# A change to a kernel

A Trainium2 kernel in Tile. Each change is traced through the code before it is run; then its result is given, and at the end why.

## The inputs

From the reference program:

~~~python
D_MODEL = 1024
BATCH = 1
SEQ = 2048
DEPTH = 1
N_HEADS = 16
HEAD_DIM = D_MODEL // N_HEADS
N_MIXERS = 2
CHUNK = 64
LEFT_CHUNKS = 8
BAND = (LEFT_CHUNKS + 1) * CHUNK
REL_CLIP = 128
N_REL = (CHUNK - 1) + REL_CLIP + 1
Q_BLOCK = 128
D_FF = int(math.ceil(D_MODEL * 8 / 3 / 256) * 256)
N_A_LAYERS = (DEPTH + N_MIXERS - 1) // N_MIXERS
RMS_EPS = 1e-6
kernel_name = "hybrid_chunkattn_stickbreak_trunk"
_drawn_inputs = setup_inputs
def setup_inputs(seed: int = 0) -> dict:
    key = jax.random.key(seed)
    ks = jax.random.split(key, 12)
    d, f = D_MODEL, D_FF
    nrm = lambda k, shape, fan: jax.random.normal(k, shape, jnp.float32) * (fan ** -0.5)
    gain = lambda k: 1.0 + 0.02 * jax.random.normal(k, (DEPTH, d), jnp.float32)
    return {
        "x": jax.random.normal(ks[0], (BATCH, SEQ, d), jnp.float32),
        "g_pre_mix": gain(ks[1]),
        "g_post_mix": gain(ks[2]),
        "w_qkv": nrm(ks[3], (DEPTH, d, 3 * d), d),
        "w_o": nrm(ks[4], (DEPTH, d, d), d),
        "rel_bias": 0.5 * jax.random.normal(ks[5], (N_A_LAYERS, N_HEADS, N_REL), jnp.float32),
        "g_pre_ffn": gain(ks[6]),
        "g_post_ffn": gain(ks[7]),
        "w_gate": nrm(ks[8], (DEPTH, d, f), d),
        "w_up": nrm(ks[9], (DEPTH, d, f), d),
        "w_down": nrm(ks[10], (DEPTH, f, d), f),
    }
def setup_inputs(seed=0):
    import zlib
    import numpy as np
    out = dict(_drawn_inputs(seed))
    spreads = {}
    factors = {'g_post_mix': 3.414, 'g_pre_ffn': 3.305, 'g_post_ffn': 4.957}
    for name, (base, spread) in spreads.items():
        noise = np.random.default_rng([zlib.crc32(name.encode()), seed]).standard_normal(out[name].shape)
        drawn = base * np.exp(spread * noise) if base else spread * noise
        out[name] = __import__('jax').numpy.asarray(drawn.astype(out[name].dtype))
    for name, factor in factors.items():
        out[name] = (out[name] * factor).astype(out[name].dtype)
    return out
~~~

## The kernel

This version passes the check below. Parts that the changes do not touch are left out, as marked.

~~~python
# ... lines 1 to 3 stand in the diff
from concourse import mybir
from concourse._compat import with_exitstack
from concourse.masks import make_identity
F32 = mybir.dt.float32
F32R = mybir.dt.float32r
AF = mybir.ActivationFunctionType
ALU = mybir.AluOpType
PSUM = bass.MemoryType.PSUM
DRAM = bass.MemoryType.DRAM
P = 128
D = 1024
SEQ = 2048
NH = 16
NPAIR = NH // 2
DFF = 2816
KT = D // P
HALF = 512
GROUP = 2 * HALF
NG = SEQ // GROUP
NF = DFF // P
# ... lines 24 to 26 left out
EPS = 1e-6
BIG = 1.0e38
C512 = 0.216
C256 = 0.110
QK_COST = 2 * KT * 3 * C512
V_COST = 4 * KT * 3 * C256
@with_exitstack
def trunk(
    ctx: ExitStack,
    tc: tile.TileContext,
    x: bass.AP,
    gains: bass.AP,
    w_a: bass.AP,
    w_o: bass.AP,
    rel_bias: bass.AP,
    w_gu: bass.AP,
    w_d: bass.AP,
    out: bass.AP,
):
    nc = tc.nc
    pe, act, dve, pool, sp = nc.tensor, nc.scalar, nc.vector, nc.gpsimd, nc.sync
    const = ctx.enter_context(tc.tile_pool(name="const", bufs=1))
    dram = ctx.enter_context(tc.tile_pool(name="dram", bufs=1, space=DRAM))
    wp = ctx.enter_context(tc.tile_pool(name="wp", bufs=2))
    hp = ctx.enter_context(tc.tile_pool(name="hp", bufs=2))
    xp = ctx.enter_context(tc.tile_pool(name="xp", bufs=2))
    ps = ctx.enter_context(tc.tile_pool(name="ps", bufs=2, space=PSUM))
    ident = const.tile([P, P], F32, name="ident")
    make_identity(nc, ident)
    neg_half = const.tile([P, 1], F32, name="neg_half")
    dve.memset(neg_half, -0.5)
    ones = const.tile([P, P], F32, name="ones")
    dve.memset(ones, 1.0)
    gt = const.tile([P, 4, KT], F32, name="gt")
    sp.dma_start(gt, gains)
    PRE_MIX, POST_MIX, PRE_FFN, POST_FFN = range(4)
    x1_d = [dram.tile([P, KT, HALF], F32, name=f"x1_{i}") for i in range(2 * NG)]
# ... lines 64 to 70 stand in the diff
        dve.memset(ext, 0.0)
        sp.dma_start(ext[:, 64 : 64 + N_REL], rel_bias)
        dve.tensor_copy(
            ext[:, 64 + N_REL :],
            ext[:, 63 + N_REL : 64 + N_REL].to_broadcast([NH, EXT - 64 - N_REL]),
        )
        sp.dma_start(ext_d, ext)
    plan = []
    for g in range(NG):
        plan += [w_a[n] for n in range(3 * NPAIR // 2)]
        plan += [w_o[c] for c in range(4)] * 2
    for g in range(NG):
        for c in range(NF // 2):
            plan += [w_gu[2 * c], w_gu[2 * c + 1], w_d[c]]
    ready = []
    def fetch():
        n = len(ready)
        if n == len(plan):
            return
        hi = wp.tile([P, 2048], F32R, tag="whi", name=f"whi_{n}")
        lo = wp.tile([P, 2048], F32R, tag="wlo", name=f"wlo_{n}")
        for c in range(2):
            s = slice(c * 1024, c * 1024 + 1024)
            raw = wp.tile([P, 1024], F32, tag="raw", name=f"raw_{n}_{c}", bufs=1)
            sp.dma_start(raw, plan[n][:, s])
            act.activation(hi[:, s], raw, AF.Copy)
            dve.tensor_tensor(lo[:, s], raw, hi[:, s].bitcast(F32), op=ALU.subtract)
        ready.append((hi, lo))
    taken = [0]
    def take(kk, ahead=True):
        n = taken[0]
        taken[0] += 1
        if len(ready) == n:
            fetch()
        if ahead:
            fetch()
        return tuple(w.rearrange("p (k c) -> p k c", k=kk) for w in ready[n])
    def products(pt, a_hi, a_lo, b_hi, b_lo, first, last):
# ... lines 109 to 188 stand in the diff
    ats = {}
    qs, ks, vs, bias = {}, {}, {}, {}
    def bias_tile(h):
        t = phase["ap"].tile([P, 640], F32, tag="bias", name=f"bias{h}", bufs=3)
        e = ext_d[h : h + 1, 0:1]
        sp.dma_start(t, bass.AP(tensor=e.tensor, offset=e.offset, ap=[[1, P], [1, 640]]))
        pool.memset(t[0:64, 0:64], -BIG)
        pool.memset(t[64:128, 576:640], -BIG)
        return t
    def v_job(g, s, j, whi, wlo):
        ap, ht = phase["ap"], hts[s]
        if s == 0 and g > 0:
            v = ap.tile([P, 4, 256], F32, tag="v", name=f"vh_{g}_{j}", bufs=5)
            sp.dma_start(v, vhist_d[g - 1][j])
            vs[g, -1, j] = v
        v = ap.tile([P, 4, 256], F32, tag="v", name=f"v_{g}_{s}_{j}", bufs=5)
        for t2 in range(2):
            pt = ps.tile([P, 2, 256], F32, tag="mm", name="pv_")
            for u in range(2):
                c = slice((2 * t2 + u) * P, (2 * t2 + u) * P + P)
                for k in range(KT):
                    products(
                        pt[:, u, :], ht[:, 0, k, c], ht[:, 1, k, c], whi[:, k, :], wlo[:, k, :],
                        k == 0, k == KT - 1,
                    )
                    yield 3 * C256
            act.activation(v[:, 2 * t2 : 2 * t2 + 2, :], pt, AF.Copy)
# ... lines 216 to 228 stand in the diff
            for k in range(KT):
                products(
# ... lines 231 to 260 stand in the diff
        def __init__(self, g, s, p):
            self.g, self.s, self.p = g, s, p
            self.prev = (g, s) != (0, 0)
            self.sc = {}
            self.pT = None
        def blocks(self, ib):
            if not self.prev:
                return [(r, r) for r in range(ib + 1)]
            return [(r, 4 - ib + r if r <= ib else r - 1 - ib) for r in range(5)]
        def scores(self, ib):
            g, s, p = self.g, self.s, self.p
            ap = phase["ap"]
            if (g, p, "bias") not in bias:
                bias[g, p, "bias"] = [bias_tile(2 * p + h) for h in range(2)]
            q, kk = qs[g, s, p], ks[g, p]
            low, cols = heads[0], slice(ib * P, ib * P + P)
            if self.prev:
                n, k0 = 640, s * HALF + ib * P
                cuts = [(P, 512, 768), (768, 1024, 1408)]
            else:
                n, k0 = (ib + 1) * P, HALF
                cuts = [(0, n), (512, 512 + n)]
            st = phase["psa"].tile([P, 3 * HALF], F32, tag="S", name="st", bufs=1)
            for h in range(2):
                c0 = cuts[h][0]
                for a, b in zip(cuts[h][:-1], cuts[h][1:]):
                    key = slice(k0 + a - c0, k0 + b - c0)
                    pe.matmul(st[:, a:b], q[:, h, cols], kk[:, h, key], start=True, stop=False)
                    pe.matmul(st[:, a:b], q[low, 2 + h, cols], kk[low, h, key], start=False, stop=True)
            for h in range(2):
                c0 = cuts[h][0]
                sc = scratch("sc")
                nmax = ap.tile([P, 1], F32, tag="nmax", name="nmax", bufs=4)
                rows = ap.tile([P, 2], F32, tag="rows", name="rows", bufs=4)
# ... lines 295 to 308 left out
        def transposed(self, ib, fill):
            if self.pT is None:
                t = xp.tile([P, 10 * HALF], F32, tag="big", name="pT", bufs=1)
                self.pT = t.rearrange("p (h r q) -> p h r q", h=2, r=5)
            cols = slice(ib * P, ib * P + P)
            sc = [self.sc.pop((ib, h)) for h in range(2)]
            blocks = self.blocks(ib)
            for h in range(2):
                part = blocks[:4]
                tt = phase["psa"].tile([P, 4, P], F32, tag="tt", name="tt", bufs=2)
                for u, (r, b) in enumerate(part):
                    pe.transpose(tt[:, u, :], sc[h][:, b * P : b * P + P], ident)
                dst = self.pT[:, h, 0 : len(part), cols]
                if h == 0:
                    dve.tensor_copy(dst, tt[:, : len(part), :])
                else:
                    act.activation(dst, tt[:, : len(part), :], AF.Copy)
            fill()
            if self.prev:
                r, b = blocks[4]
                tt = phase["psa"].tile([P, 4, P], F32, tag="tt", name="tt", bufs=2)
                for h in range(2):
                    pe.transpose(tt[:, h, :], sc[h][:, b * P : b * P + P], ident)
                dve.tensor_copy(self.pT[:, :, 4, cols], tt[:, 0:2, :])
        def output(self):
            g, s, p = self.g, self.s, self.p
            j = p // 2
            cur = vs[g, s, j]
            before = (vs[g, 0, j] if s else vs.get((g, -1, j))) if self.prev else None
            terms = [(0, cur, 0, 0, HALF)]
            for r in range(1, 5 if self.prev else 4):
                if self.prev:
                    terms.append((r, before, r - 1, 0, r * P))
                if r < 4:
                    terms.append((r, cur, r, r * P, HALF))
            po = phase["psa"].tile([P, HALF], F32, tag="po", name="po", bufs=1)
            for n, (r, v, kb, c0, c1) in enumerate(terms):
                for h in range(2):
                    c = (p % 2) * P + h * 64
                    pe.matmul(
                        po[heads[h], c0:c1], v[:, kb, c : c + 64], self.pT[:, h, r, c0:c1],
                        start=n == 0, stop=n == len(terms) - 1,
                    )
            if p < NPAIR - 1:
                ot = xp.tile([P, HALF], F32, tag="io", name="ot", bufs=3)
                dve.tensor_copy(ot, po)
                sp.dma_start(attn_d[2 * g + s][p], ot)
            else:
                at = ats[g, s]
                act.activation(at[:, 0, p, :], po, AF.Copy)
# ... lines 359 to 492 stand in the diff
                    said.add(("qk", g, s, p))
                if p % 2 == 0:
                    vw = take(KT)
                    for s in range(2):
# ... lines 497 to 577 stand in the diff
    ctx.enter_context(tc.manual_schedule(engines={mybir.EngineType.PE}))
    phase["ap"] = stack_a.enter_context(tc.tile_pool(name="ap", bufs=2))
    phase["psa"] = stack_a.enter_context(tc.tile_pool(name="psa", bufs=2, space=PSUM))
    work = dense()
    spent = [0.0]
    owed = [0.0]
    def fill(t):
        owed[0] += t
        while owed[0] > 0:
            c = next(work)
            if c is None:
                owed[0] = 0.0
# ... lines 590 to 603 stand in the diff
        for p in range(NPAIR):
            seq = []
            if p == 0:
                seq = [("qk", 1), ("v", 1)]
            else:
                seq = [("qk", 0), ("qk", 1)] + ([("v", 0), ("v", 1)] if p % 2 == 0 else [])
            for kind, s in seq:
                total += QK_COST if kind == "qk" else V_COST
                i = 2 * p + s
                due.append((4 * i - 1.4 if kind == "qk" else 4 * i + 4, total))
        slots = 8 * NPAIR
        for t in range(-1, slots):
            left = [(c - spent[0]) / max(d - t, 0.5) for d, c in due if c > spent[0]]
            rate = max(left + [3.8])
            if t + 1 < slots:
                job = jobs[(t + 1) // 4]
                until(("qk", g, job.s, job.p))
                job.scores((t + 1) % 4)
            fill(0.25 * rate)
            if t > 0 and t % 4 == 0:
                jobs[t // 4 - 1].output()
                i = t // 4 - 1
                fill(0.2 * rate)
# ... lines 627 to 641 stand in the diff
    import numpy as np
    a = {k: np.asarray(v) for k, v in inputs.items()}
    def rows(w):
        return np.transpose(w.reshape(-1, P, w.shape[1]), (1, 0, 2))
    wqkv, wo, wg, wu, wd = (rows(a[n][0]) for n in ("w_qkv", "w_o", "w_gate", "w_up", "w_down"))
    slabs = []
    for p in range(NPAIR):
        slabs.append(
            np.concatenate([wqkv[:, :, P * p : P * p + P], wqkv[:, :, D + P * p : D + P * p + P]], axis=2)
        )
        if p % 2 == 0:
            c = 2 * D + P * p
            slabs.append(wqkv[:, :, c : c + 256])
    gu = [
        np.concatenate([wg[:, :, P * f : P * f + P], wu[:, :, P * f : P * f + P]], axis=2) for f in range(NF)
    ]
    gains = np.stack([a[n][0] for n in ("g_pre_mix", "g_post_mix", "g_pre_ffn", "g_post_ffn")])
    return {
        "x": np.transpose(a["x"].reshape(SEQ // HALF, HALF, KT, P), (0, 3, 2, 1)),
        "gains": np.transpose(gains.reshape(4, KT, P), (2, 0, 1)),
# ... lines 662 to 665 left out
        "w_d": np.stack([wd[:, 2 * c : 2 * c + 2, :].reshape(P, 2048) for c in range(NF // 2)]),
    }
def kernel(**inputs):
    import numpy as np
    import concourse.bacc as bacc
    from concourse.bass_utils import run_bass_kernel_spmd
# ... lines 672 to 674 left out
    for name in _INS:
        v = np.ascontiguousarray(laid[name])
        arrays[f"in_{name}"] = v
        args.append(nc.dram_tensor(f"in_{name}", v.shape, mybir.dt.from_np(v.dtype), kind="ExternalInput").ap())
# ... lines 679 to 684 left out
~~~

## The check

Each version is built for the chip and then run in the instruction-level simulator with its race detector on. The run must end, and the outputs must be finite and agree with the reference within bounds. A version can fail by a data race, a semaphore race, a deadlock, NaN or inf, wrong values, a read of memory that it has not written, or a refusal by the build. The simulator fills memory that was never written with NaN and refuses most reads of bytes that still belong to an earlier tile. Tile gives a tile its slot at its first write; tiles of one tag take their slots in the order in which the code first writes them, while other ready work may be reordered; a deadlock over slots is found when the kernel is built.

## Change 1, to the kernel above

~~~diff
--- before.py
+++ after.py
@@ -1,3 +1,4 @@
+from collections import deque
 from contextlib import ExitStack
 import concourse.bass as bass
 import concourse.tile as tile
@@ -64,7 +65,7 @@
     attn_d = [[dram.tile([P, HALF], F32, name=f"attn_{p}_{i}") for p in range(NPAIR)] for i in range(2 * NG)]
     khist_d = [[dram.tile([P, 2, HALF], F32, name=f"kh_{p}_{g}") for p in range(NPAIR)] for g in range(NG - 1)]
     vhist_d = [[dram.tile([P, 4, 256], F32, name=f"vh_{j}_{g}") for j in range(NPAIR // 2)] for g in range(NG - 1)]
-    n_bounce = [0]
+    n_bounce, n_ht = [0], [0]
     ext_d = dram.tile([NH, EXT], F32, name="ext_d")
     with tc.tile_pool(name="extp", bufs=1) as extp:
         ext = extp.tile([NH, EXT], F32, name="ext")
@@ -109,80 +110,131 @@
         pe.matmul(pt, a_hi, b_hi, start=first, stop=False)
         pe.matmul(pt, a_hi, b_lo, start=False, stop=False)
         pe.matmul(pt, a_lo, b_hi, start=False, stop=last)
+    later = deque()
+    credit = [0.0]
+    def tick(w):
+        credit[0] += w
+        while later and credit[0] >= later[0][0]:
+            cost, step = later.popleft()
+            credit[0] -= cost
+            step()
+        if not later:
+            credit[0] = 0.0
+    def drain():
+        while later:
+            later.popleft()[1]()
+    def pause(w):
+        return [(w, lambda: None)]
     def scratch(name):
         return xp.tile([P, 640], F32, tag="sc", name=name, bufs=4)
     def add_square(src, total, first, eng):
         if first:
             act.activation(total, src, AF.Square)
             return
-        sq = scratch("sq")[:, :HALF]
+        sq = scratch("sq")[:, : src.shape[-1]]
         act.activation(sq, src, AF.Square)
         eng.tensor_tensor(total, total, sq, op=ALU.add)
-    def rstd_rows(total, dst, near=False):
-        pt = ps.tile([P, 4, P], F32, tag="mm", name="pssq")
-        for b in range(4):
-            pe.transpose(pt[:, b, :], total[:, b * P : b * P + P], ident)
-        m = const.tile([P, 4], F32, tag="ms", name="ms", bufs=2)
-        dve.reduce_sum(m, pt, axis=mybir.AxisListType.X)
-        dve.tensor_scalar(m, m, 1.0 / D, EPS, op0=ALU.mult, op1=ALU.add)
-        r = const.tile([P, 4], F32, tag="rs", name="rs", bufs=2)
-        pool.tensor_tensor(r, m, neg_half.to_broadcast([P, 4]), op=ALU.pow)
-        if near:
+    def rstd_steps(total, dst, near=False, keep=None):
+        nb = total.shape[-1] // P
+        r = {}
+        def by_token():
+            pt = ps.tile([P, 4, P], F32, tag="mm", name="pssq")
+            for b in range(nb):
+                pe.transpose(pt[:, b, :], total[:, b * P : b * P + P], ident)
+            m = const.tile([P, 4], F32, tag="ms", name="ms", bufs=2)
+            dve.reduce_sum(m[:, :nb], pt[:, :nb, :], axis=mybir.AxisListType.X)
+            dve.tensor_scalar(m[:, :nb], m[:, :nb], 1.0 / D, EPS, op0=ALU.mult, op1=ALU.add)
+            r[0] = const.tile([P, 4], F32, tag="rs", name="rs", bufs=2) if keep is None else keep
+            pool.tensor_tensor(r[0][:, :nb], m[:, :nb], neg_half.to_broadcast([P, nb]), op=ALU.pow)
+            if near:
+                return
+            d = dram.tile([4, P], F32, name=f"rstd_{n_bounce[0]}")
+            n_bounce[0] += 1
+            sp.dma_start(d.rearrange("b t -> t b"), r[0])
+            e = d[0:1, 0:1]
+            sp.dma_start(dst, bass.AP(tensor=e.tensor, offset=e.offset, ap=[[0, P], [1, HALF]]))
+        def spread():
             diag = scratch("diag")[:, :HALF].rearrange("p (b t) -> p b t", b=4)
             pt = ps.tile([P, 4, P], F32, tag="mm", name="prs")
-            for b in range(4):
-                dve.tensor_scalar(diag[:, b, :], ident, r[:, b : b + 1], 1.0, op0=ALU.mult, op1=ALU.mult)
+            for b in range(nb):
+                dve.tensor_scalar(diag[:, b, :], ident, r[0][:, b : b + 1], 1.0, op0=ALU.mult, op1=ALU.mult)
                 pe.matmul(pt[:, b, :], ones, diag[:, b, :], start=True, stop=True)
-            act.activation(dst, pt.rearrange("p b t -> p (b t)"), AF.Copy)
-            return
-        d = dram.tile([4, P], F32, name=f"rstd_{n_bounce[0]}")
-        n_bounce[0] += 1
-        sp.dma_start(d.rearrange("b t -> t b"), r)
-        e = d[0:1, 0:1]
-        sp.dma_start(dst, bass.AP(tensor=e.tensor, offset=e.offset, ap=[[0, P], [1, HALF]]))
+            act.activation(dst, pt[:, :nb, :].rearrange("p b t -> p (b t)"), AF.Copy)
+        return [(1.0, by_token)] + (pause(4.0) + [(1.0, spread)] if near else [])
     class Prep:
-        def __init__(self, src, gain):
-            self.src, self.gain = src, gain
-        def load(self, eng=None):
+        def __init__(self, s, src, gain):
+            self.s, self.src, self.gain = s, src, gain
+        def buffer(self):
             t = xp.tile([P, 10 * HALF], F32, tag="big", name="prep", bufs=1)
             self.t = t.rearrange("p (k c) -> p k c", k=10)
-            for k in range(KT):
-                sp.dma_start(self.t[:, k, :], self.src[:, k, :])
-                add_square(self.t[:, k, :], self.t[:, 8, :], k == 0, eng or pool)
+            self.total, self.r = self.t[:, 8, :], self.t[:, 9, :]
+        def load(self, eng=None, w=2.0):
+            def one(k):
+                def go():
+                    if k == 0:
+                        self.buffer()
+                    sp.dma_start(self.t[:, k, :], self.src[:, k, :])
+                    add_square(self.t[:, k, :], self.total, k == 0, eng or pool)
+                return w, go
+            return [one(k) for k in range(KT)]
         def rstd(self, near=False):
-            rstd_rows(self.t[:, 8, :], self.t[:, 9, :], near)
+            return [(0.0, lambda: later.extendleft(reversed(rstd_steps(self.total, self.r, near))))]
+        def load_only(self):
+            def one(k):
+                def go():
+                    if k == 0:
+                        t = self.r
+                        self.buffer()
+                        self.r = t
+                    sp.dma_start(self.t[:, k, :], self.src[:, k, :])
+                return 1.0, go
+            return [one(k) for k in range(KT)]
         def norm(self):
-            for k in range(KT):
-                h = self.t[:, k, :]
-                dve.scalar_tensor_tensor(
-                    h, h, gt[:, self.gain, k : k + 1], self.t[:, 9, :], op0=ALU.mult, op1=ALU.mult
-                )
-        def split(self, name):
-            ht = hp.tile([P, 2, KT, HALF], F32R, tag="ht", name=name)
-            for k in range(KT):
-                h = self.t[:, k, :]
-                act.activation(ht[:, 0, k, :], h, AF.Copy)
-                dve.tensor_tensor(ht[:, 1, k, :], h, ht[:, 0, k, :].bitcast(F32), op=ALU.subtract)
-            return ht
+            def one(k):
+                def go():
+                    h = self.t[:, k, :]
+                    dve.scalar_tensor_tensor(
+                        h, h, gt[:, self.gain, k : k + 1], self.r, op0=ALU.mult, op1=ALU.mult
+                    )
+                return 1.0, go
+            return [one(k) for k in range(KT)]
+        def split(self, w=1.0):
+            def one(k):
+                def go():
+                    if k == 0:
+                        self.ht = ht_tile(self.s)
+                        hts[self.s] = self.ht
+                    h = self.t[:, k, :]
+                    act.activation(self.ht[:, 0, k, :], h, AF.Copy)
+                    dve.tensor_tensor(
+                        self.ht[:, 1, k, :], h, self.ht[:, 0, k, :].bitcast(F32), op=ALU.subtract
+                    )
+                return w, go
+            return [one(k) for k in range(KT)]
+    def ht_tile(s):
+        n_ht[0] += 1
+        return hp.tile([P, 2, KT, HALF], F32R, tag=f"ht{s}", name=f"ht_{n_ht[0]}", bufs=1)
     class Post:
-        def __init__(self, y, nrm, gain, res, dst, first=0):
-            self.first = first
-            self.y, self.gain, self.res, self.dst = y, gain, res, dst
-            self.total = nrm
+        def __init__(self, y, total, gain, res, dst):
+            self.y, self.total, self.gain, self.res, self.dst = y, total, gain, res, dst
         def square(self, dt, src, eng=None):
             add_square(src, self.total, dt == 0, eng or pool)
         def rstd(self, near=False):
-            rstd_rows(self.total, self.total, near)
-        def write(self, eng=None):
-            for dt in range(KT):
-                y = self.y[self.first + dt]
-                io = xp.tile([P, HALF], F32, tag="io", name="res", bufs=3)
-                sp.dma_start(io, self.res[:, dt, :])
-                dve.scalar_tensor_tensor(
-                    y, y, gt[:, self.gain, dt : dt + 1], self.total, op0=ALU.mult, op1=ALU.mult
-                )
-                (eng or pool).tensor_tensor(io, io, y, op=ALU.add)
-                sp.dma_start(self.dst[:, dt, :], io)
+            return rstd_steps(self.total, self.total, near)
+        def write(self, w=2.0, eng=None):
+            def one(dt):
+                def go():
+                    y = self.y[dt]
+                    n = y.shape[-1]
+                    io = xp.tile([P, HALF], F32, tag="io", name="res", bufs=3)[:, :n]
+                    sp.dma_start(io, self.res[:, dt, :])
+                    dve.scalar_tensor_tensor(
+                        y, y, gt[:, self.gain, dt : dt + 1], self.total, op0=ALU.mult, op1=ALU.mult
+                    )
+                    (eng or pool).tensor_tensor(io, io, y, op=ALU.add)
+                    sp.dma_start(self.dst[:, dt, :], io)
+                return w, go
+            return [one(dt) for dt in range(KT)]
     heads = (slice(0, 64), slice(64, 128))
     phase = {}
     hts = {}
@@ -216,13 +268,8 @@
         vs[g, s, j] = v
         if s == 1 and g + 1 < NG:
             sp.dma_start(vhist_d[g][j], v)
-    def qk_job(g, s, p, whi, wlo, start=None, middle=None, end=None):
-        if start:
-            start()
-        ap, ht = phase["ap"], hts[s]
-        q = ap.tile([P, 4, HALF], F32R, tag="q", name=f"q_{g}_{s}_{p}", bufs=2)
-        here = slice((s + 1) * HALF, (s + 2) * HALF)
-        a, b = heads
+    def qk_job(g, s, p, whi, wlo):
+        ht = hts[s]
         for which in range(2):
             pt = ps.tile([P, HALF], F32, tag="mm", name="pqk")
             c = slice(which * P, which * P + P)
@@ -231,30 +278,30 @@
                     pt, whi[:, k, c], wlo[:, k, c], ht[:, 0, k, :], ht[:, 1, k, :], k == 0, k == KT - 1
                 )
                 yield 3 * C512
-                if which == 0 and k == KT // 2 and middle:
-                    middle()
-            if which == 1 and end:
-                end()
             t = xp.tile([P, HALF], F32, tag="io", name="t", bufs=3)
             act.activation(t, pt, AF.Copy, scale=(0.125, 1.0)[which])
-            if which == 0:
-                for h, own in enumerate(heads):
-                    act.activation(q[a, h, :], t[own, :], AF.Copy)
-                    dve.tensor_tensor(q[a, 2 + h, :], t[own, :], q[a, h, :].bitcast(F32), op=ALU.subtract)
-                    pool.tensor_scalar(q[b, h, :], t[own, :], 1.0, 1.0, op0=ALU.mult, op1=ALU.mult)
-            else:
-                if s == 0:
-                    kk = ap.tile([P, 2, 3 * HALF], F32R, tag="k", name=f"k_{g}_{p}", bufs=2)
-                    ks[g, p] = kk
-                    if g > 0:
-                        sp.dma_start(kk[:, :, 0:HALF].bitcast(F32), khist_d[g - 1][p])
-                kk = ks[g, p]
-                for h, own in enumerate(heads):
-                    act.activation(kk[a, h, here], t[own, :], AF.Copy)
-                    dve.tensor_tensor(
-                        kk[b, h, here], t[own, :], kk[a, h, here].bitcast(F32), op=ALU.subtract
-                    )
-        qs[g, s, p] = q
+            keep_qk(g, s, p, which, t)
+    def keep_qk(g, s, p, which, t):
+        ap = phase["ap"]
+        a, b = heads
+        if which == 0:
+            q = ap.tile([P, 4, HALF], F32R, tag="q", name=f"q_{g}_{s}_{p}", bufs=2)
+            qs[g, s, p] = q
+            for h, own in enumerate(heads):
+                act.activation(q[a, h, :], t[own, :], AF.Copy)
+                dve.tensor_tensor(q[a, 2 + h, :], t[own, :], q[a, h, :].bitcast(F32), op=ALU.subtract)
+                pool.tensor_scalar(q[b, h, :], t[own, :], 1.0, 1.0, op0=ALU.mult, op1=ALU.mult)
+            return
+        here = slice((s + 1) * HALF, (s + 2) * HALF)
+        if s == 0:
+            kk = ap.tile([P, 2, 3 * HALF], F32R, tag="k", name=f"k_{g}_{p}", bufs=2)
+            ks[g, p] = kk
+            if g > 0:
+                sp.dma_start(kk[:, :, 0:HALF].bitcast(F32), khist_d[g - 1][p])
+        kk = ks[g, p]
+        for h, own in enumerate(heads):
+            act.activation(kk[a, h, here], t[own, :], AF.Copy)
+            dve.tensor_tensor(kk[b, h, here], t[own, :], kk[a, h, here].bitcast(F32), op=ALU.subtract)
         if s == 1 and g + 1 < NG:
             sp.dma_start(khist_d[g][p], kk[:, :, here].bitcast(F32))
     class Attend:
@@ -359,134 +406,188 @@
                 dve.tensor_tensor(at[:, 1, p, :], po, at[:, 0, p, :].bitcast(F32), op=ALU.subtract)
             said.add(("pv", g, s, p))
     def gather(g, s):
-        at = hp.tile([P, 2, KT, HALF], F32R, tag="ht", name=f"at_{g}_{s}")
+        at = ht_tile(s)
         for p in range(NPAIR - 1):
             a = xp.tile([P, HALF], F32, tag="io", name="al", bufs=3)
             sp.dma_start(a, attn_d[2 * g + s][p])
             act.activation(at[:, 0, p, :], a, AF.Copy)
             dve.tensor_tensor(at[:, 1, p, :], a, at[:, 0, p, :].bitcast(F32), op=ALU.subtract)
         ats[g, s] = at
-    def o_half(g, s, at_step):
+    def o_half(g, s, beside, at):
         while (g, s) not in ats:
             yield None
-        at = ats[g, s]
+        src = ats[g, s]
         ap = phase["ap"]
+        i = 2 * g + s
         tag, per, bufs = (("k", 6, 2), ("v", 2, 5))[s]
         y = []
         def more():
-            t = ap.tile([P, per * HALF], F32, tag=tag, name=f"y_{len(y)}", bufs=bufs)
+            t = ap.tile([P, per * HALF], F32, tag=tag, name=f"y_{i}_{len(y)}", bufs=bufs)
             y.extend(t.rearrange("p (k c) -> p k c", k=per)[:, n, :] for n in range(per))
-        more()
-        i = 2 * g + s
-        post = Post(y, y[0], POST_MIX, x[i], x1_d[i], 1)
+        def total():
+            if s == 0:
+                more()
+                return y.pop(0)
+            return ap.tile([P, HALF], F32, tag="nrm", name=f"nrm_{i}", bufs=1)
+        post = Post(y, total(), POST_MIX, x[i], x1_d[i])
+        posts[g, s] = post
         for dt in range(KT):
             if dt % 2 == 0:
                 whi, wlo = take(KT)
-            if dt in at_step:
+            if dt == at:
                 while ("pv", g, 1, NPAIR - 1) not in said:
                     yield None
-                at_step[dt]()
+                later.extend(beside)
             pt = ps.tile([P, HALF], F32, tag="mm", name="py")
             c = slice((dt % 2) * P, (dt % 2) * P + P)
             for k in range(KT):
                 while k == KT - 1 and ("pv", g, s, NPAIR - 1) not in said:
                     yield None
                 products(
-                    pt, whi[:, k, c], wlo[:, k, c], at[:, 0, k, :], at[:, 1, k, :], k == 0, k == KT - 1
+                    pt, whi[:, k, c], wlo[:, k, c], src[:, 0, k, :], src[:, 1, k, :], k == 0, k == KT - 1
                 )
                 yield 3 * C512
-            if len(y) == dt + 1:
+            if len(y) == dt:
                 while s == 0 and ("pv", g, 1, NPAIR - 1) not in said:
                     yield None
                 more()
-            act.activation(y[dt + 1], pt, AF.Copy)
+            act.activation(y[dt], pt, AF.Copy)
             post.square(dt, pt)
-        posts[g, s] = post
-    def gate_up(f, s, whi, wlo, start=None, middle=None, end=None):
-        if start:
-            start()
-        pts = []
-        for which in range(2):
-            pt = ps.tile([P, HALF], F32, tag="mm", name="pgu")
-            c = slice(which * P, which * P + P)
-            for k in range(KT):
-                products(
-                    pt, whi[:, k, c], wlo[:, k, c], hts[s][:, 0, k, :], hts[s][:, 1, k, :],
-                    k == 0, k == KT - 1,
-                )
-                yield 3 * C512
-                if which == 0 and k == KT // 2 and middle:
-                    middle()
-            pts.append(pt)
-        if end:
-            end()
+    def gate_up_half(which, s, whi, wlo):
+        pt = ps.tile([P, HALF], F32, tag="mm", name="pgu")
+        c = slice(which * P, which * P + P)
+        for k in range(KT):
+            products(
+                pt, whi[:, k, c], wlo[:, k, c], hts[s][:, 0, k, :], hts[s][:, 1, k, :], k == 0, k == KT - 1
+            )
+            yield 3 * C512
+        return pt
+    def activate(f, s, gate, up):
         fp = phase["fp"]
         if f % 2 == 0 and s == 0:
             phase["a_hi"] = fp.tile([P, 2, GROUP], F32R, tag="ahi", name=f"ahi_{f}", bufs=2)
             phase["a_lo"] = fp.tile([P, 2, GROUP], F32R, tag="alo", name=f"alo_{f}", bufs=2)
         a_hi, a_lo = phase["a_hi"], phase["a_lo"]
         a = scratch("a")[:, :HALF]
-        act.activation(a, pts[0], AF.Silu)
-        dve.tensor_tensor(a, a, pts[1], op=ALU.mult)
+        act.activation(a, gate, AF.Silu)
+        dve.tensor_tensor(a, a, up, op=ALU.mult)
         cols = slice(s * HALF, s * HALF + HALF)
         act.activation(a_hi[:, f % 2, cols], a, AF.Copy)
         dve.tensor_tensor(a_lo[:, f % 2, cols], a, a_hi[:, f % 2, cols].bitcast(F32), op=ALU.subtract)
-    def down(c, whi, wlo, accs, posts=None, at_step=None):
+    def gate_up(f, s, whi, wlo):
+        gate = yield from gate_up_half(0, s, whi, wlo)
+        up = yield from gate_up_half(1, s, whi, wlo)
+        if f == 0 and s == 0:
+            drain()
+            if "fp" not in phase:
+                stack_a.close()
+                open_ffn()
+        activate(f, s, gate, up)
+    def down(c, whi, wlo, accs, cols, dts=range(KT), post=None, ahead=0):
         a_hi, a_lo = phase["a_hi"], phase["a_lo"]
-        for n in range(2 * KT):
-            s, dt = n // KT, n % KT
-            if at_step and n in at_step:
-                at_step[n]()
-            cols = slice(s * HALF, s * HALF + HALF)
+        n = cols.stop - cols.start
+        pts = {}
+        def part(dt, k):
+            if dt not in pts:
+                pts[dt] = phase["psf"].tile([P, HALF], F32, tag="pd", name="pd", bufs=6)[:, :n]
             d = slice(dt * P, dt * P + P)
-            pt = phase["psf"].tile([P, HALF], F32, tag="pd", name="pd", bufs=6)
-            for k in range(2):
-                products(
-                    pt, whi[:, k, d], wlo[:, k, d], a_hi[:, k, cols], a_lo[:, k, cols], k == 0, k == 1
-                )
-            yield 6 * C512
-            acc = accs[dt][:, cols]
+            products(
+                pts[dt], whi[:, k, d], wlo[:, k, d], a_hi[:, k, cols], a_lo[:, k, cols], k == 0, k == 1
+            )
+            return 3 * C512 * n / HALF
+        for dt in range(ahead):
+            yield part(dt, 0)
+        for dt in dts:
+            if dt >= ahead:
+                yield part(dt, 0)
+            yield part(dt, 1)
+            acc, pt = accs[dt][:, cols], pts.pop(dt)
             if c == 0:
                 dve.tensor_copy(acc, pt)
             else:
                 dve.tensor_tensor(acc, pt, acc, op=ALU.add)
-            if posts:
-                posts[s].square(dt, acc)
-    def run(*steps):
-        def go():
-            for f in steps:
-                f()
-        return go
+            if post:
+                post.square(dt, acc, dve if n < HALF else None)
+    def begin(whi, wlo, vhi, vlo):
+        ap = phase["ap"]
+        a, b = heads
+        u = ht_tile(0)
+        first = Prep(0, x[0], PRE_MIX)
+        first.buffer()
+        g_ = gt[:, PRE_MIX, :]
+        for k in range(KT):
+            h = first.t[:, k, :]
+            sp.dma_start(h, x[0][:, k, :])
+            act.activation(u[:, 0, k, :], h, AF.Copy, scale=g_[:, k : k + 1])
+            dve.scalar_tensor_tensor(
+                u[:, 1, k, :], h, g_[:, k : k + 1], u[:, 0, k, :].bitcast(F32), op0=ALU.mult, op1=ALU.subtract
+            )
+        for k in range(KT):
+            add_square(first.t[:, k, :], first.total, k == 0, dve)
+        rstd = ap.tile([P, HALF], F32, tag="nrm", name="rstd_0", bufs=1)
+        r = const.tile([P, 4], F32, name="rstd_col")
+        pts = []
+        for which in range(2):
+            pt = ps.tile([P, HALF], F32, tag="mm", name="pqk")
+            c = slice(which * P, which * P + P)
+            for k in range(KT):
+                products(pt, whi[:, k, c], wlo[:, k, c], u[:, 0, k, :], u[:, 1, k, :], k == 0, k == KT - 1)
+                yield 3 * C512
+            pts.append(pt)
+        later.extend(rstd_steps(first.total, rstd, keep=r))
+        second = Prep(1, x[1], PRE_MIX)
+        later.extend(second.load(dve, 0.6) + pause(3.0) + second.rstd(True))
+        both = zip(second.norm(), second.split())
+        later.extend((0.3, step) for pair in both for _, step in pair)
+        v = ap.tile([P, 4, 256], F32, tag="v", name="v_0", bufs=5)
+        for t2 in range(2):
+            pt = phase["psa"].tile([P, 2, 256], F32, tag="tt", name="pv_", bufs=2)
+            for n in range(2):
+                c = slice((2 * t2 + n) * P, (2 * t2 + n) * P + P)
+                for k in range(KT):
+                    products(
+                        pt[:, n, :], u[:, 0, k, c], u[:, 1, k, c], vhi[:, k, :], vlo[:, k, :],
+                        k == 0, k == KT - 1,
+                    )
+                    yield 3 * C256
+            for n in range(2):
+                m = 2 * t2 + n
+                act.activation(v[:, m, :], pt[:, n, :], AF.Copy, scale=r[:, m : m + 1])
+        vs[0, 0, 0] = v
+        for which in range(2):
+            t = xp.tile([P, HALF], F32, tag="io", name="t", bufs=3)
+            dve.scalar_tensor_tensor(t, pts[which], (0.125, 1.0)[which], rstd, op0=ALU.mult, op1=ALU.mult)
+            keep_qk(0, 0, 0, which, t)
+        drain()
+        again = Prep(0, x[0], PRE_MIX)
+        again.r = rstd
+        later.extend(again.load_only() + again.norm() + again.split())
     def dense():
-        preps = [Prep(x[s], PRE_MIX) for s in range(2)]
-        preps[0].load(dve)
-        fetch()
-        preps[0].rstd(True)
-        preps[0].norm()
-        hts[0] = preps[0].split("h_0_0")
-        preps[1].load()
-        def split(n, name):
-            def go():
-                hts[n] = preps[n].split(name)
-            return go
+        halves = [slice(0, HALF), slice(HALF, GROUP)]
         for g in range(NG):
             for p in range(NPAIR):
                 qw = take(KT, ahead=p > 0)
                 if p == 0:
                     vw = take(KT, ahead=False)
                     if g == 0:
-                        steps = dict(end=run(preps[1].rstd, preps[1].norm, split(1, "h_0_1")))
+                        yield from begin(*qw, *vw)
                     else:
                         last = posts[g - 1, 1]
-                        steps = dict(start=split(1, f"h_{g}_1"), middle=last.rstd, end=last.write)
-                    yield from qk_job(g, 0, 0, *qw, **steps)
+                        sp1 = preps[1].split()
+                        later.extend(sp1[:4] + last.rstd() + sp1[4:] + pause(6.0) + last.write())
+                        yield from qk_job(g, 0, 0, *qw)
+                        drain()
+                        yield from v_job(g, 0, 0, *vw)
                     said.add(("qk", g, 0, 0))
-                    yield from v_job(g, 0, 0, *vw)
-                    said.add(("v", g))
+                    if g > 0:
+                        said.add(("start", g))
                     yield from qk_job(g, 1, 0, *qw)
                     said.add(("qk", g, 1, 0))
                     fetch()
                     yield from v_job(g, 1, 0, *vw)
+                    if g == 0:
+                        drain()
+                        said.add(("start", g))
                     continue
                 for s in range(2):
                     yield from qk_job(g, s, p, *qw)
@@ -497,81 +598,96 @@
                         yield from v_job(g, s, p // 2, *vw)
             n = 2 * (g + 1)
             preps = (
-                [Prep(x[n + s], PRE_MIX) for s in range(2)]
+                [Prep(s, x[n + s], PRE_MIX) for s in range(2)]
                 if g + 1 < NG
-                else [Prep(x1_d[s], PRE_FFN) for s in range(2)]
+                else [Prep(s, x1_d[s], PRE_FFN) for s in range(2)]
             )
-            yield from o_half(g, 0, {6: preps[0].load})
-            first = posts[g, 0]
+            yield from o_half(g, 0, preps[0].load() + pause(5.0) + preps[0].rstd(), 5)
+            drain()
+            first = posts[g, 0].write()
             yield from o_half(
                 g, 1,
-                {
-                    1: run(preps[0].rstd, first.rstd), 2: run(preps[0].norm, split(0, f"h_{g + 1}_0")),
-                    3: preps[1].load, 4: first.write, 6: preps[1].rstd, 7: preps[1].norm,
-                },
+                pause(6.0) + preps[0].norm() + posts[g, 0].rstd() + preps[0].split() + preps[1].load()
+                + first[:3] + preps[1].rstd() + first[3:] + preps[1].norm(),
+                0,
             )
+            drain()
         for g in range(NG):
             end = g == NG - 1
+            if g == 0:
+                post = posts[NG - 1, 1]
+                sp1 = preps[1].split()
+                later.extend(sp1[:4] + post.rstd() + sp1[4:] + pause(4.0) + post.write())
+            else:
+                pq = [posts["f", g - 1, s] for s in range(2)]
+                later.extend(pause(4.0) + pq[1].rstd() + pq[0].write() + pause(2.0) + pq[1].write())
             accs = None
             for c in range(NF // 2):
                 for f in (2 * c, 2 * c + 1):
                     if end and f == NF - 1:
                         break
                     w = take(KT)
-                    hooks = [{}, {}]
-                    if f == 0 and g == 0:
-                        post = posts[NG - 1, 1]
-                        hooks[0] = dict(
-                            start=split(1, "h2_0_1"), middle=post.rstd, end=run(post.write, close_attention)
-                        )
-                    elif f == 0:
-                        pq = [posts["f", g - 1, s] for s in range(2)]
-                        hooks[0] = dict(start=split(1, f"h2_{g}_1"), middle=pq[1].rstd, end=pq[0].write)
-                        hooks[1] = dict(end=pq[1].write)
-                    elif not end and f == NF - 4:
-                        preps = [Prep(x1_d[2 * (g + 1) + s], PRE_FFN) for s in range(2)]
-                        hooks[0] = dict(start=preps[0].load)
-                    elif not end and f == NF - 3:
-                        hooks[0] = dict(start=preps[0].rstd)
-                        hooks[1] = dict(start=preps[0].norm)
-                    elif not end and f == NF - 1:
-                        hooks[0] = dict(end=split(0, f"h2_{g + 1}_0"))
-                        hooks[1] = dict(middle=lambda: preps[1].load(dve))
-                    for s in range(2):
-                        yield from gate_up(f, s, *w, **hooks[s])
+                    if not end and f == NF - 4:
+                        preps = [Prep(s, x1_d[2 * (g + 1) + s], PRE_FFN) for s in range(2)]
+                        p0 = preps[0]
+                        later.extend(p0.load() + pause(6.0) + p0.rstd() + pause(12.0) + p0.norm())
+                    yield from gate_up(f, 0, *w)
+                    if not end and f == NF - 1:
+                        drain()
+                        later.extend(preps[0].split() + preps[1].load(dve, 1.0))
+                    yield from gate_up(f, 1, *w)
                 if accs is None:
                     accs = [
                         phase["fp"].tile([P, GROUP], F32, tag=f"acc{dt}", name=f"acc_{g}_{dt}", bufs=1)
                         for dt in range(KT)
                     ]
                 if c < NF // 2 - 1:
-                    yield from down(c, *take(2), accs)
+                    wd = take(2)
+                    for s in range(2):
+                        yield from down(c, *wd, accs, halves[s])
                     continue
-                mine = []
-                for s in range(2):
-                    nrm = phase["fp"].tile([P, HALF], F32, tag="nrm", name=f"nrm_{g}_{s}", bufs=2)
-                    cols = slice(s * HALF, s * HALF + HALF)
-                    mine.append(
-                        Post([t[:, cols] for t in accs], nrm, POST_FFN, x1_d[2 * g + s], out[2 * g + s])
+                def post_of(s, c0, n):
+                    nrm = phase["fp"].tile([P, HALF], F32, tag="nrm", name=f"nrm_{g}_{s}_{c0}", bufs=2)
+                    here = slice(c0, c0 + n)
+                    cols = slice(s * HALF + c0, s * HALF + c0 + n)
+                    i = 2 * g + s
+                    return Post(
+                        [t[:, cols] for t in accs], nrm[:, :n], POST_FFN, x1_d[i][:, :, here], out[i][:, :, here]
                     )
-                    posts["f", g, s] = mine[-1]
                 if not end:
-                    steps = {4: preps[1].rstd, 8: preps[1].norm, 12: mine[0].rstd}
-                    yield from down(c, *take(2), accs, mine, steps)
+                    wd = take(2)
+                    later.extend(pause(3.0) + preps[1].rstd() + pause(12.0) + preps[1].norm() + preps[1].split())
+                    for s in range(2):
+                        posts["f", g, s] = post_of(s, 0, HALF)
+                        if s == 0:
+                            yield from down(c, *wd, accs, halves[0], post=posts["f", g, 0])
+                        else:
+                            yield from down(c, *wd, accs, halves[1], range(2), posts["f", g, 1])
+                            for _, step in posts["f", g, 0].rstd():
+                                step()
+                            yield from down(c, *wd, accs, halves[1], range(2, KT), posts["f", g, 1])
+                    drain()
                     continue
+                f = NF - 1
                 w = take(KT)
                 wd = take(2)
                 yield from gate_up(f, 0, *w)
-                yield from gate_up(f, 1, *w)
-                yield from down(c, *wd, accs, mine, {10: mine[0].rstd, 11: mine[0].write})
-                mine[1].rstd(True)
-                mine[1].write(dve)
+                gate = yield from gate_up_half(0, 1, *w)
+                p0 = post_of(0, 0, HALF)
+                yield from down(c, *wd, accs, halves[0], post=p0)
+                later.extend(pause(4.0) + p0.rstd() + pause(6.0) + p0.write(1.0))
+                up = yield from gate_up_half(1, 1, *w)
+                activate(f, 1, gate, up)
+                p1 = post_of(1, 0, 256)
+                yield from down(c, *wd, accs, slice(HALF, HALF + 256), post=p1, ahead=6)
+                later.extend(pause(3.0) + p1.rstd(True) + p1.write(0.5))
+                p2 = post_of(1, 256, 256)
+                yield from down(c, *wd, accs, slice(HALF + 256, GROUP), post=p2)
+                later.extend(p2.rstd(True) + p2.write(0.0, dve))
+                drain()
     def open_ffn():
         phase["fp"] = stack_f.enter_context(tc.tile_pool(name="fp", bufs=2))
         phase["psf"] = stack_f.enter_context(tc.tile_pool(name="psf", bufs=2, space=PSUM))
-    def close_attention():
-        stack_a.close()
-        open_ffn()
     said = set()
     posts = {}
     stack_a, stack_f = ExitStack(), ExitStack()
@@ -590,14 +706,16 @@
                 return
             spent[0] += c
             owed[0] -= c
+            tick(c / (3 * C512))
     def until(key):
         while key not in said:
             c = next(work)
             assert c is not None, key
             spent[0] += c
             owed[0] -= c
+            tick(c / (3 * C512))
     for g in range(NG):
-        until(("v", g))
+        until(("start", g))
         spent[0] = owed[0] = 0.0
         jobs = [Attend(g, i % 2, i // 2) for i in range(2 * NPAIR)]
         due, total = [], 0.0
@@ -627,15 +745,16 @@
             else:
                 fill(0.2 * rate)
             if t >= 0:
-                jobs[t // 4].transposed(t % 4, lambda: fill(0.15 * rate))
-            fill(0.4 * rate)
+                jobs[t // 4].transposed(t % 4, lambda: fill(0.45 * rate))
+            fill(0.1 * rate)
             for s in range(2):
                 if (g, s) not in ats and ("qk", g, s, NPAIR - 1) in said and ("pv", g, s, NPAIR - 2) in said:
                     gather(g, s)
         fill(2.0)
         jobs[-1].output()
     for c in work:
-        pass
+        tick(c / (3 * C512))
+    drain()
     stack_f.close()
 _INS = ["x", "gains", "w_a", "w_o", "rel_bias", "w_gu", "w_d"]
 def _layout(inputs):
~~~

### Trace

1. Hunks in order.
- Import `deque`; counter `n_ht`.
- `later`, `tick`, `drain`, `pause`: a host-side queue that decides where steps are emitted.
- `rstd_rows` becomes `rstd_steps` (`by_token`, optional `spread`), using PSUM tag "mm", const tags "ms"/"rs" and a DRAM bounce.
- `Prep` and `Post` return step lists; "big" keeps one slot; "ht" becomes "ht0"/"ht1", one slot each.
- `qk_job` is split into itself and `keep_qk`.
- `o_half` takes its total from a y slice for s=0 and from a new "nrm" tile for s=1.
- `gate_up` is halved; `down` gains column ranges and `ahead`.
- New `begin` for the first group: PSUM "mm" twice, "tt" twice, "nrm", `rstd_col`, "big", "ht0".
- `dense` is reordered; the last group's tail is split into 256-column parts.
- Driver: `tick` after each yield, key "start", fill shares moved.

2. The queue. `tick(c / (3 * C512))` follows each yield: a `3 * C512` yield counts 1.0 and a `3 * C256` yield counts 0.110/0.216 = 0.51. An empty queue sets credit to 0. `deque.extendleft(reversed(...))` preserves step order, so `Prep.rstd` inserts its steps at the front in order. No chip object is touched here.

3. `begin`, first trips. `take(KT, ahead=False)` runs twice and fills both slots of `whi`/`wlo`. `u = ht_tile(0)`; each k loads h, writes `u[:, 0, k, :]` with scale `g_`, and `u[:, 1, k, :]` as h·g minus the high part. The squares are of raw x, because h is not overwritten, which is what the norm needs. `first.total` is plane 8, first written by `act.activation(total, src, AF.Square)` at k=0. The values are sound up to here.

4. PSUM in `begin`. The pool is `ps = ...tile_pool(name="ps", bufs=2, space=PSUM)` and the diff does not change it. The loop `for which in range(2)` makes `pt = ps.tile([P, HALF], F32, tag="mm", name="pqk")`, runs eight k trips of three matmuls into each, and does `pts.append(pt)`. Neither tile is copied out in this loop. After 16 yields both "mm" slots hold raw q and k sums. The banks agree: "S" is 1536·4 = 6144 bytes = 3 banks, "tt" 2, "po" 1, "mm" 2, all 8 of PSUM. No spare bank exists.

5. Who reads the two `pqk` tiles? Only `dve.scalar_tensor_tensor(t, pts[which], (0.125, 1.0)[which], rstd, ...)`, after the v loop. So each slot is freed only after that DVE instruction, which takes `rstd` as a tensor input.

6. Who writes `rstd`? `later.extend(rstd_steps(first.total, rstd, keep=r))`, with `near=False`, so one step `(1.0, by_token)` does it all. The v loop yields 0.51 each, so `by_token` is emitted after the second yield: 1.02 ≥ 1.0. In it:
- `pt = ps.tile([P, 4, P], F32, tag="mm", name="pssq")`, first written by `pe.transpose(pt[:, b, :], ...)`;
- `dve.reduce_sum(m...)` reads `pt`;
- `pool.tensor_tensor(r[0]...)` reads m;
- `sp.dma_start(d..., r[0])`, then `sp.dma_start(dst, ...)` writes `rstd`.

7. Is there a slot for `pssq`? It is the third "mm" tile and needs the first `pqk` released. That release waits for the STT on `pts[0]`; the STT waits for `rstd`; `rstd` waits for the bounce DMA, `r`, `m`, and the transposes into `pssq`. The chain returns to its start.

8. Could reordering break the circle? Every edge is a data dependency or a slot release. The PE order is also fixed by `tc.manual_schedule(engines={mybir.EngineType.PE})`, and tiles of one tag are first written in code order. `pssq` cannot go ahead of the `pqk` tiles. The v products were put in `phase["psa"]` tag "tt", which spares "mm" for them, but the norm's own tile was not moved. The earlier version had no such ring: `preps[0].rstd(True)` ran before any `pqk` tile was written, and `qk_job` copied each `pt` to `t` by an ACT copy without a norm operand. The ring therefore stands.

9. The same question at the tail: `gate` holds one "mm" slot, `up` takes the other, and `p0.rstd()` is emitted after pause 4 plus 1, five trips into `up`. Its `pssq` needs `gate` released. The reader is `act.activation(a, gate, AF.Silu)`, which needs neither `up` nor the norm, so ACT can run it ahead. That place need not hang.

10. Order of the remaining reads in `begin`. `r` is written in `by_token` before `act.activation(v..., scale=r[:, m : m + 1])` is emitted; [P,1] scale operands are what the Trainium skill states ScalarE accepts. `drain()` precedes `again`, so `hts[1]` exists before `qk_job(0, 1, 0)`. The second `drain()` in `dense` makes sure that `hts[0]` is set before p=1. Names close.

11. "big" with one slot: `second.buffer()` is emitted after `by_token`, the last reader of `first.total`, so alone it waits only on that. "ht0" is rewritten by `again.split()` after the v products, the last reader of `u`. `pd` uses 6 banks after `stack_a.close()`, beside "mm" 2: 8 again. `open_ffn` is guarded by `"fp" not in phase`. The full SBUF sum cannot be formed, since lines are left out.

12. Weighing. Step 7 is independent of timing and is met in the first few PE instructions of the kernel: two held accumulators wait for a norm that needs a third tile of a two-slot tag. The forecast is a slot deadlock that the build finds. The only thing that would overturn it is a third "mm" slot, and the printed pool line gives two.

Verdict before the run: it deadlocks (chance of passing: 3 in 100).

### Result

The version deadlocked.

~~~text
DeadlockException: Deadlock detected!
Tile prep_295 (needed by I-296, InstDMACopy from kernel.py::176) is waiting for a slot of tag 'big' of pool 'xp' (bufs=1); all of that tag's slots are held by prep_170.
Tile bias3_1198 (needed by I-1199, InstDMACopy from kernel.py::246) is waiting for a slot of tag 'bias' of pool 'ap' (bufs=3); all of that tag's slots are held by bias0_703, bias1_707, bias2_1194.
Tile pssq_277 (needed by I-278, InstMatmult from kernel.py::143) is waiting for a slot of tag 'mm' of pool 'ps' (bufs=2); all of that tag's slots are held by pqk_219, pqk_244.
Tile raw_2_1_566 (needed by I-567, InstDMACopy from kernel.py::96) is waiting for a slot of tag 'raw' of pool 'wp' (bufs=1); all of that tag's slots are held by raw_2_0_562.
Tile whi_2_560 (needed by I-564, InstActivation from kernel.py::97) is waiting for a slot of tag 'whi' of pool 'wp' (bufs=2); all of that tag's slots are held by whi_0_149, whi_1_159.
If the tiles on a line above must be live at the same time, raise bufs= for their tag or give some of them another tag.
  line 799, in kernel: with tile.TileContext(nc) as tc:
~~~

## Trying a fix

Step 7 found it. The third line of the message is its ring: `pssq_277` waits for tag 'mm', whose two slots are held by `pqk_219` and `pqk_244`, and their readers need `rstd`. A repair can give this one norm tile a slot outside 'mm'; `tt` has two, and `begin` holds one.

~~~diff
--- before.py
+++ after.py
@@ -139,5 +139,6 @@
         r = {}
         def by_token():
-            pt = ps.tile([P, 4, P], F32, tag="mm", name="pssq")
+            src, tag = (ps, "mm") if keep is None else (phase["psa"], "tt")
+            pt = src.tile([P, 4, P], F32, tag=tag, name="pssq", bufs=2)
             for b in range(nb):
                 pe.transpose(pt[:, b, :], total[:, b * P : b * P + P], ident)
~~~

The first `pssq` takes the second `tt` slot beside the open `pv_`, so `rstd` and `r` are made while both `pqk` sums stay held. The norm of `second` still asks for `mm`, but its wait ends with the reads of `pts`, which need only `rstd` and free `io` slots. PSUM stays at 8 banks. The remaining risk is a later ring over `q`, `k` or `io`, since group 0 now starts with more dense work done. Chance of passing: 77 in 100.

The patched version deadlocked.

~~~text
DeadlockException: Deadlock detected!
Tile bias1_5837 (needed by I-5838, InstDMACopy from kernel.py::247) is waiting for a slot of tag 'bias' of pool 'ap' (bufs=3); all of that tag's slots are held by bias0_5833, bias14_4518, bias15_4522.
Tile res_5473 (needed by I-5474, InstDMACopy from kernel.py::231) is waiting for a slot of tag 'io' of pool 'xp' (bufs=3); all of that tag's slots are held by res_5424, res_5435, res_5446.
Tile sq_4792 (needed by I-4793, InstActivation from kernel.py::135) is waiting for a slot of tag 'sc' of pool 'xp' (bufs=4); all of that tag's slots are held by sc_4701, sc_4708, sc_4736, sc_4743.
Tile prep_5039 (needed by I-5040, InstDMACopy from kernel.py::177) is waiting for a slot of tag 'big' of pool 'xp' (bufs=1); all of that tag's slots are held by pT_4812.
[cut]
~~~

### A second try, on top of the first

The first fault is gone: `pssq` is no longer named and tracing order reaches job 15 of group 0; another fault, hidden before, shows. The message is cut. Change 1 ends group 0's start after `v_job(g, 1, 0, *vw)`, then resets `spent`, yet `seq` for p == 0 still bills that qk and v: 20.9 of 229.5. At t = 60 about 212.4 is spent, so the unpayable 17.0 over 0.5 makes `rate` about 34. `fill(0.2 * rate)` completes dt 0 and 1, so `sq_4792` waits on four `sc` tiles while holding an `mm` slot. `fill(0.45 * rate)` then puts dt 3's matmuls, needing that slot, before the `blocks[4]` transposes that release `sc_4701` and `sc_4708`. The bill must match the work left.

~~~diff
--- before.py
+++ after.py
@@ -724,5 +724,5 @@
             seq = []
             if p == 0:
-                seq = [("qk", 1), ("v", 1)]
+                seq = [("qk", 1), ("v", 1)] if g > 0 else []
             else:
                 seq = [("qk", 0), ("qk", 1)] + ([("v", 0), ("v", 1)] if p % 2 == 0 else [])
~~~

Group 0 is now billed 208.5, so at t = 60 nothing is due and `rate` is 3.8: about six yields of 0.648 per slot. A dt takes eight, so dt 3 cannot come before the transposes that free `sc`. Group 1 keeps its bill, because its s = 1 jobs do run after its start. Risks left are a slot ring in the feed-forward part, the part of the message that was cut, and SBUF space. Chance of passing: 77 in 100.

The patched version passed the check.

The pass confirms the two edits together; the run of the first patch alone already had no `pssq` in the printed part of its message. It does not show the value of `rate`, and the patched version was not run on a chip. The printed part of the second message shows the four `sc` tiles but no line for 'mm': that link is read from the code, and the cut lines could not be checked against it. It is dt 1's `py`, which the Square into `sq_4792` reads, that holds the 'mm' slot, not `sq_4792` itself. Both faults are cured, the second by pace: nothing in the code forbids dt 3's matmuls ahead of the `blocks[4]` transposes if `rate` were as high again. Given up are one `tt` slot briefly in the v loop and the higher `rate` that the wrong bill gave group 0; by the printed lines the "po" bank, idle in `begin`, could hold this tile too. "229.5" is 229.4.

## Why change 1 failed

The rule, from the pool line and the message: a tile cannot get a slot whose holder's release depends on that tile. In the kernel before the change `preps[0].rstd(True)` ran before any `pqk`, and an ACT copy freed each `pqk` without a norm.

The second run adds a rule from the driver and the order of the PE: what the bill counts as left when `spent` is reset should be what `dense` still has to do, since a large surplus turns into a large `rate` once the due times pass. The work then emitted can put matmuls that need a held slot ahead of the transposes that would free it. Before the change `said.add(("v", g))` came ahead of the s = 1 jobs in both groups, so the bill was true.

On a chip. The build stops while the instructions are being ordered, so no program exists and nothing reaches a chip.

The trace in hindsight. The forecast was right, by the right cause: steps 5 to 7 decide it and hold. Step 4, "No spare bank exists", holds only in that all 8 banks are assigned: a second `tt` slot is free when `by_token` comes, and the patched version uses it. False words: step 12, "first few PE instructions": 2·8·3 = 48 matmuls plus 6 of the v loop, 54 in all, precede the first transpose into `pssq`. Step 12, "The only thing that would overturn it is a third "mm" slot": another tag's bank does so too. Step 9 is not contradicted: the patched version passes with those tail lines as they were. Step 1 names the key "start", but no step weighs it against `seq`, so the second fault went unseen. Step 11 formed no SBUF total, since lines are left out.

To carry over. When a change delays the read of an accumulator until a later-computed factor is ready, list every tile that computing the factor needs and check that none is of a tag whose slots the waiting accumulators already fill. When it also moves the point where a schedule starts counting, check that the work billed is the work still to come.
